# A change to a kernel

A Trainium2 kernel in raw Bass. Each change is traced through the code before it is run; then its result is given, and at the end why.

## The inputs

From the reference program:

~~~python
D_MODEL = 1024
BATCH = 1
SEQ = 256
DEPTH = 2
N_HEADS = 16
QK_NOPE_DIM = 64
QK_ROPE_DIM = 32
QK_DIM = QK_NOPE_DIM + QK_ROPE_DIM
V_HEAD_DIM = 64
Q_LORA_RANK = 384
KV_LORA_RANK = 256
ROPE_THETA = 10000.0
Q_BLOCK = 128
HYENA_WIDTH = 1024
HYENA_ORDER = 2
SHORT_CONV_WIDTH = 3
FILTER_EMB_DIM = 33
FILTER_HIDDEN = 64
DECAY_TARGET = 1e-2
FAST_DECAY_PCT = 0.3
SLOW_DECAY_PCT = 1.5
N_EXPERTS = 16
EC_CAPACITY_FACTOR = 2
EXPERT_FF = 1408
N_BRANCHES = 2
RMS_EPS = 1e-6
COL_Q = 0
COL_KV = COL_Q + Q_LORA_RANK
COL_KROPE = COL_KV + KV_LORA_RANK
COL_HYENA = COL_KROPE + QK_ROPE_DIM
COL_GATE = COL_HYENA + (HYENA_ORDER + 1) * HYENA_WIDTH
IN_COLS = COL_GATE + N_BRANCHES * D_MODEL
kernel_name = "hybrid_mla_hyena_ec_moe_encoder"
~~~

The reference program's inputs, by name, type and shape:

~~~text
x: float32 [1, 256, 1024]
norm1_w: float32 [2, 1024]
w_in: float32 [2, 1024, 5792]
q_a_norm_w: float32 [2, 384]
w_q_b: float32 [2, 384, 1536]
kv_a_norm_w: float32 [2, 256]
w_kv_b: float32 [2, 256, 2048]
q_norm_w: float32 [2, 96]
k_norm_w: float32 [2, 96]
short_conv_w: float32 [2, 3, 3072]
short_conv_b: float32 [2, 3072]
filt_w1: float32 [2, 33, 64]
filt_b1: float32 [2, 64]
filt_freq1: float32 [2, 64]
filt_w2: float32 [2, 64, 64]
filt_b2: float32 [2, 64]
filt_freq2: float32 [2, 64]
filt_w3: float32 [2, 64, 2048]
filt_skip: float32 [2, 2, 1024]
w_attn_branch: float32 [2, 1024, 1024]
w_hyena_branch: float32 [2, 1024, 1024]
w_out: float32 [2, 1024, 1024]
norm2_w: float32 [2, 1024]
router_w: float32 [2, 1024, 16]
expert_w_gate: float32 [2, 16, 1024, 1408]
expert_w_up: float32 [2, 16, 1024, 1408]
expert_w_down: float32 [2, 16, 1408, 1024]
~~~

## The kernel

This version passes the check below. Parts that the changes do not touch are left out, as marked.

~~~python
from contextlib import ExitStack
import concourse.bass as bass
from concourse import mybir
F32 = mybir.dt.float32
ALU = mybir.AluOpType
ACT = mybir.ActivationFunctionType
AX = mybir.AxisListType
ds = bass.ds
P = 128
D, S, DEPTH = 1024, 256, 2
SB, DB = S // P, D // P
NH, NOPE, ROPE, VD = 16, 64, 32, 64
QK = NOPE + ROPE
# ... lines 14 to 17 left out
LAT = QR + ROPE + KVR
# ... lines 19 to 23 left out
CT = P // CAP
FB = 3
FT = FB * P
NF_TILES = FF // P
TILES = [[FB * j + b for j in range(CT) if FB * j + b < NF_TILES] for b in range(FB)]
# ... lines 29 to 31 left out
HW = 512
QC = 256
HELD = 2
HELD_AT = 5 * FF + 2 * FT
CONST_AT = 4 * FF
EPS = 1e-6
FREE = 1
# ... lines 39 to 41 left out
RING = len(SLOT_AT)
ROWS_HOMES = 3
# ... lines 44 to 49 left out
GBU = 2 * SLOT - A_COLS
SPARE = 3584
REGION = 12 * 1024 + SPARE + DB * S + 3072
SCR = NF_TILES * D + A_COLS - REGION
UNIT_HOMES = ((4, 0, 1, 2, 3, 4, 0, 1, 2, 3, 4, 0, 1, 2, 5, 6, 7),
# ... lines 55 to 57 left out
def unit_loads(L, n):
    home = UNIT_HOMES[L][n]
    return UNIT_HOMES[0].count(home) * L + UNIT_HOMES[L][0:n + 1].count(home)
# ... lines 61 to 93 left out
def build(nc, x, vecs, fvecs, qkw_in, consts_in, decay_in, w_lat, w_q_b, units_in,
          filt12, filt3, filt3_next, w_ga, w_gbu, w_down, w_down_last, out):
    with ExitStack() as ctx:
# ... lines 97 to 101 left out
        region = sb("region", REGION + 24 * S)
# ... lines 103 to 106 left out
        xnT_t = sb("xnT", DB * S)
        uT_t = region[:, REGION:REGION + 24 * S]
# ... lines 109 to 115 left out
        def bank(b, n=512, off=0, rows=P, row0=0):
            return ps_t[row0:row0 + rows, b, off:off + n]
        ident = cst[:, C_ID:C_ID + P]
        x3 = xt[:, :].rearrange("p (b d) -> p b d", b=SB)
        xnT = xnT_t[:, :].rearrange("p (i s) -> p i s", i=DB)
        xn2 = xnT_t[:, :].rearrange("p (b d) -> p b d", b=SB)
        uT = uT_t[:, :].rearrange("p (c s) -> p c s", s=S)
        aT = aT_t[:, :].rearrange("p (i s) -> p i s", s=S)
        xw = R[:, 0:DB * S].rearrange("p (i s) -> p i s", i=DB)
        q_t = R[:, 0:SB * NH * QK].rearrange("p (b c) -> p b c", b=SB)
        k0 = SB * NH * QK
        k_t = R[:, k0:2 * k0].rearrange("p (b c) -> p b c", b=SB)
        q_nope, k_nope = (a[:, :, 0:NH * NOPE].rearrange("p b (h c) -> p b h c", h=NH) for a in (q_t, k_t))
        q_rope, k_rope = (a[:, :, NH * NOPE:NH * QK].rearrange("p b (h c) -> p b h c", h=NH) for a in (q_t, k_t))
        v_t = R[:, 2 * k0:2 * k0 + SB * D].rearrange("p (b c) -> p b c", b=SB)
# ... lines 131 to 133 left out
        h1T = (R[0:64, 10688:10688 + S], xnT_t[0:64, 960:960 + S])
        rr = (R[0:64, 10944:10944 + 768], xnT_t[0:64, 192:960])
        habs = (R[:, 10688:11712], xnT_t[:, 1024:2048])
# ... lines 137 to 146 left out
        hflt = ([W[:, i * 1024:(i + 1) * 1024].rearrange("p (b c) -> p b c", b=SB) for i in range(2)],
                [spec[1][:, 1, 0:SB, HW:D], xnT_t[:, 0:1024].rearrange("p (b c) -> p b c", b=SB)])
        terms = W[0:NK, 0:2048].rearrange("p (k c) -> p k c", k=4)
        yf = region[0:NK, 12 * 1024:12 * 1024 + 2048].rearrange("p (k c) -> p k c", k=4)
        gm_t = W[:, 1024:2048].rearrange("p (t c) -> p t c", t=2)
        ksq = aT_t[:, :].rearrange("p (b h c) -> p b h c", b=SB, h=NH)
# ... lines 153 to 158 stand in the diff
        gselT = uT_t[:, SCR + 2304:SCR + 2560]
        sil = uT_t[:, SCR + 2560:SCR + 2560 + FT]
        hid_e = sil
        pick = uT_t[:, SCR + 2560 + FT:SCR + 2816 + FT].rearrange("p (b c) -> p b c", b=SB)
        hT = late[:, 0:FT]
# ... lines 164 to 187 left out
        krB = uT_t[:, 2600:2664].rearrange("p (b t c) -> p b t c", b=SB, t=2)
        qsq = uT_t[:, 3072:6144].rearrange("p (b c) -> p b c", b=SB)
# ... lines 190 to 199 left out
        def unit(L, n):
            home = UNIT_HOMES[L][n]
            if home >= RING:
                return R[:, (home - RING) * UNIT:(home - RING + 1) * UNIT]
            return ring[:, SLOT_AT[home]:SLOT_AT[home] + UNIT]
        def unit8(L, n):
            return unit(L, n).rearrange("p (i c) -> p i c", i=DB)
# ... lines 207 to 214 left out
        names = """one_dve half_dve consts_in dft_in vec_in fvec_in qkw_in filt_in decay_in wqb_in filt3_in wgbu_in wga_third_in wga_last_in wu_tail_in out_done
        norm1_rms r_dve r2_dve xT_psum xw_dve xw_act r_psum xnT_dve lat_psum lat_rms lat_ready latT_psum latT_dve latT_act
        filt_psum arg_dve sin_act q_psum q_act kv_psum kv_dve ksq_act qkss_dve qkrms_act qw_pool kw_pool rqk_dve kr_pool qkw_scaled qk_ready
        proj_psum conv_act conv_dve
        qkT_psum qkT_act score_psum max_dve exp_act p_dve pT_psum pT_dve pv_psum oT_act
# ... lines 220 to 226 stand in the diff
        s = {n: sem(n) for n in names}
        x_in = [sem(f"x_in{t}") for t in range(SB)]
        wlat_in = [sem(f"wlat_in{k}") for k in range(2)]
        wd_in = [sem(f"wd_in{b}") for b in range(5)]
        wga_in = [sem(f"wga_in{i}") for i in range(2)]
        unit_in = [sem(f"unit_in{i}") for i in range(RING + ROWS_HOMES)]
        block = ctx.enter_context(nc.Block())
        @block.sync
        def _(sp):
            for L in range(DEPTH):
                def unit_is_used(n):
                    if n == 0:
                        sp.wait_ge(s["kv_psum"], (L + 1) * 8)
                    elif n < 7:
                        sp.wait_ge(s["proj_psum"], L * 24 + 4 * n)
                    elif n < 11:
                        sp.wait_ge(s["gate_psum"], L * 8 + (4 if n < 9 else 8))
# ... lines 244 to 250 stand in the diff
                else:
                    sp.wait_ge(s["h_dve"], (L + 1) * 4)
                sp.wait_ge(s["up_done"], L * E + FREE)
                for k in range(2):
                    cols = slice(DB * LAT // 2 * k, DB * LAT // 2 * (k + 1))
                    sp.dma_start(ring[:, M1AT + cols.start:M1AT + cols.stop], w_lat[L, :, cols]).then_inc(wlat_in[k], 16)
                def load_unit(n):
                    sp.dma_start(unit(L, n), units_in[L, n]).then_inc(unit_in[UNIT_HOMES[L][n]], 16)
# ... lines 259 to 267 left out
                sp.wait_ge(s["xs_dve"], L * NG * 4 + FREE)
                sp.dma_start(fvec[:, :], fvecs[L]).then_inc(s["fvec_in"], 16)
                if L > 0:
                    sp.wait_ge(s["o_psum"], L * E + FREE)
# ... lines 272 to 275 left out
                def load_gate_b_up(e):
                    cols = slice(0, HELD_AT if e == 1 else GBU)
                    if e == 1 and L == DEPTH - 1:
                        rest = slice(CONST_AT + C_TRI - C_F, HELD_AT)
                        cols = slice(0, CONST_AT)
                        sp.dma_start(wgbu[:, rest], w_gbu[L * E + e, :, rest]).then_inc(s["wu_const_in"], 16)
                    sp.dma_start(wgbu[:, cols], w_gbu[L * E + e, :, cols]).then_inc(s["wgbu_in"], 16)
                def load_gate_a_first(cols):
                    sp.dma_start(wg_a[0][:, cols], w_ga[L * E, :, cols]).then_inc(wga_in[0], 16)
                def load_gate_a_second(c0, c1):
                    cols = slice(c0 - NF_TILES * D, c1 - NF_TILES * D)
                    sp.dma_start(region[:, c0:c1], w_ga[L * E + 1, :, cols]).then_inc(wga_in[1], 16)
                def load_gate_a_third(cols, arrived):
                    sp.dma_start(wg_a[0][:, cols], w_ga[L * E + 2, :, cols]).then_inc(arrived, 16)
                def load_gate_a_last(cols, arrived):
                    sp.dma_start(wg_a[1][:, cols], w_ga[L * E + E - 1, :, cols]).then_inc(arrived, 16)
                def load_gate_b_up_last(e):
                    for cols, arrived in ((slice(0, (UP_TAIL - 1) * FF), "wgbu_in"), (slice((UP_TAIL - 1) * FF, GBU), "wu_tail_in")):
                        sp.dma_start(wgbu[:, cols], w_gbu[L * E + e, :, cols]).then_inc(s[arrived], 16)
                def load_down(e):
                    sp.dma_start(R[:, 0:NF_TILES * D], w_down[L * E + e]).then_inc(wd_in[0], 16)
                def load_down_block(e, b, arrived):
                    cols = slice(CT * D * b, CT * D * b + len(TILES[b]) * D)
                    sp.dma_start(R[:, cols], w_down[L * E + e, :, cols]).then_inc(arrived, 16)
                for n in UNIT_ORDER[L]:
                    home = UNIT_HOMES[L][n]
                    before = [m for m in range(n) if UNIT_HOMES[L][m] == home]
# ... lines 303 to 321 left out
                sp.wait_ge(s["merged_dve"], L * 8 + 3)
                load_gate_b_up(0)
                sp.wait_ge(s["merged_dve"], L * 8 + 6)
# ... lines 325 to 327 left out
                for b in range(FB):
                    unit_is_used(14 + b)
                    load_down_block(0, b, wd_in[0])
                    if b == 0:
                        sp.wait_ge(s["merged_dve"], (L + 1) * 8)
# ... lines 333 to 335 left out
                sp.wait_ge(s["lgT_psum"], (L + 1) * SB)
# ... lines 337 to 340 left out
                sp.wait_ge(s["xn2_act"], (L + 1) * SB)
# ... lines 342 to 344 left out
                for e in range(1, E):
                    if e == 1:
# ... lines 347 to 350 left out
                        load_gate_a_third(slice(6 * FF, A_COLS), wga_in[0])
# ... lines 352 to 354 left out
                    elif last_layer and e == E - 1:
                        load_gate_a_last(slice(2 * FF, A_COLS), wga_in[1])
                    sp.wait_ge(s["up_done"], L * E + e + FREE)
                    (load_gate_b_up if e < E - 1 else load_gate_b_up_last)(e)
                    if last_layer and e == E - 2:
                        sp.wait_ge(s["gate_a"], L * E + e)
                        load_gate_a_last(slice(0, 2 * FF), s["wga_last_in"])
                    sp.wait_ge(s["o_psum"], L * E + e + FREE)
# ... lines 363 to 367 left out
                    else:
                        for b, (c0, c1) in enumerate(((0, NF_TILES), (NF_TILES, 2 * NF_TILES), (2 * NF_TILES, 3 * NF_TILES),
                                                      (3 * NF_TILES, 4 * NF_TILES - 3), (4 * NF_TILES - 3, 4 * NF_TILES))):
                            cols = slice(c0 * QC, c1 * QC)
                            sp.dma_start(R[:, cols], w_down_last[L, :, cols]).then_inc(wd_in[b], 16)
            for k, cols in enumerate((slice(0, 2 * QC), slice(2 * QC, 3 * QC), slice(3 * QC, D))):
                sp.wait_ge(s["x_dve"], DEPTH * E * 4 + X_FREE - 2 + k)
                sp.dma_start(out[0, :, cols].rearrange("(b p) d -> p b d", p=P), x3[:, :, cols]).then_inc(s["out_done"], 16)
            sp.wait_ge(s["out_done"], 48)
        @block.gpsimd
        def _(pool):
            def sum_of_halves(L):
                for it in range(4):
                    pool.wait_ge(s["habs_act"], L * 4 + it + 1)
                    nc.gpsimd.tensor_tensor(habs[L][:, 0:HW], habs[L][:, 0:HW], habs[L][:, HW:2 * HW],
                                            ALU.add).then_inc(s["habs_pool"], 1)
            for L in range(DEPTH):
# ... lines 385 to 396 left out
                pool.drain()
                pool.wait_ge(s["rqk_dve"], L + 1)
                nc.gpsimd.tensor_tensor(
                    k_nope[:, 1], k_nope[:, 1],
                    rqk[:, 3 * NH:4 * NH].unsqueeze(2).to_broadcast([P, NH, NOPE]),
# ... lines 402 to 407 stand in the diff
        def _(pe):
            mm = nc.tensor.matmul
            tp = nc.tensor.transpose
            def unit_arrived(L, n):
                pe.wait_ge(unit_in[UNIT_HOMES[L][n]], 16 * unit_loads(L, n))
            for n in ("gate_done", "up_done", "o_psum"):
                pe.sem_inc(s[n], FREE)
            def unread(count):
                for _ in range(count):
                    mm(bank(7, S), late[:, 0:P], late[:, 0:S], start=True, stop=True)
            def filter_hidden(L, k):
                if k == 0:
                    pe.wait_ge(s["dft_in"], 16)
                    pe.wait_ge(s["filt_in"], 16 * (L + 1))
                    mm(bank(7, S), w12[L][0:33, 0:P], cst[0:33, C_FEAT:C_FEAT + S],
                       start=True, stop=True).then_inc(s["filt_psum"], 1)
                else:
                    pe.wait_ge(s["consts_in"], 16)
                    pe.wait_ge(s["sin_act"], 2 * L + 1)
                    mm(bank(7, S), w12[L][:, 64:64 + P], h1T[L], start=True, stop=True).then_inc(s["filt_psum"], 1)
            def filter_time(L, it):
# ... lines 429 to 434 left out
                for t in range(SB):
                    if L == 0:
                        k = slice(64 * t, 64 * (t + 1))
                        h, w = h2T[L][k], w3[L][k, n * D + c * HW:n * D + (c + 1) * HW]
                    else:
                        k = slice(64 * n, 64 * (n + 1))
                        h, w = h2T[L][k, t * P:(t + 1) * P], w3[L][k, c * HW:(c + 1) * HW]
                    m = mm(bank(t), h, w, start=True, stop=True)
# ... lines 443 to 446 left out
            def filter_spectrum(L, it, f, bank0):
# ... lines 448 to 450 left out
                for par in range(2):
                    m = mm(bank(bank0 + par, rows=NK), basis(par, f), hflt[L][it % 2][:, par], start=True, stop=True)
                m.then_inc(s["dft_psum"], 1)
            def filter_sum(L, it, b, off):
# ... lines 455 to 457 left out
                for j in range(4):
                    m = mm(bank(b, 1, off + j), habs[L][:, j * P:(j + 1) * P], ones, start=True, stop=True)
# ... lines 460 to 484 left out
            for L in range(DEPTH):
# ... lines 486 to 573 left out
                def next_gates():
# ... lines 575 to 578 left out
                    if i >= 2 and g == 0:
                        pe.wait_ge(s["sig_act"], L * 8 + i)
                    gate_product(i, g, bank(7 if i else 2, S, g * S))
                def gate_product(i, g, dst):
# ... lines 583 to 585 left out
                    if g == 1:
                        m.then_inc(s["gate_psum"], 1)
# ... lines 588 to 655 left out
                def z_transposed(it):
# ... lines 657 to 661 left out
                    if it >= 2:
                        pe.wait_ge(s["b_dve"], L * 8 + 2 * it)
                        pe.wait_ge(s["post_dve"], L * 4 + it - 1 + FREE)
# ... lines 665 to 668 left out
                def to_spectrum(it):
                    n, c = it // 2, it % 2
                    pe.wait_ge(s["z_act"], L * 4 + max(it + 1, 2))
                    if it == 0:
                        pe.wait_ge(s["sig_act"], L * 8 + 1)
# ... lines 674 to 680 left out
                def from_spectrum(it):
                    pe.wait_ge(s["yf_dve"], L * 4 + it + 1)
                    if it >= 1:
                        pe.wait_ge(s["post_dve"], L * 4 + it - 1 + FREE + 1)
# ... lines 685 to 692 left out
                def branch(i, g):
# ... lines 694 to 699 left out
                    elif i < 2:
                        pe.wait_ge(s["post_dve"], (L + 1) * 4 + FREE)
                    elif g == 0:
                        pe.wait_ge(s["merged_dve"], L * 8 + i - 1)
                    for k in range(DB):
                        m = mm(bank(2 * (i % 2) + 1, S, g * S), unit8(L, n)[:, k, j * P:(j + 1) * P],
                               (uT if g else aT)[:, k], start=k == 0, stop=k == DB - 1)
                    if g == 1:
                        m.then_inc(s["branch_psum"], 1)
                def own_filter(it):
# ... lines 710 to 713 left out
                    if it == 0:
                        pe.wait_ge(s["sig_act"], 1)
# ... lines 716 to 753 left out
                from_spectrum(3)
                branch(1, 0)
                branch(0, 1)
                branch(1, 1)
# ... lines 758 to 806 stand in the diff
                def held(k):
                    t, c = k // 2, k % 2
                    return mm(bank(4 + k), ident, x3[:, t, c * HW:(c + 1) * HW], start=True, stop=False)
                held(0)
                pe.wait_ge(s["aff_dve"], (L + 1) * SB)
                for t in range(SB):
                    m = tp(bank(0, P, t * P, rows=E), aff[:, t], ident)
# ... lines 814 to 825 left out
                mm(bank(0, SB * E, S), tri, picked, start=True, stop=False)
                mm(bank(0, E, S + E), ones.to_broadcast([P, P]), picked[:, 0:E], start=False,
                   stop=True).then_inc(s["rank_psum"], 1)
                def group(g, last):
                    pe.wait_ge(s["pick_dve"], L * NG + g + 1)
                    pe.wait_ge(s["xn2_act"], (L + 1) * SB)
                    pe.wait_ge(s["o_act"], L * E + g * GROUP + FREE)
                    pe.wait_ge(s["o_dve"], L * E + g * GROUP + FREE)
                    def picked_rows(b):
                        if b >= 2:
                            pe.wait_ge(s["xs_dve"], 4 * (L * NG + g) + b - 1 + FREE)
                        for i in (2 * b, 2 * b + 1):
                            for t in range(SB):
                                m = mm(bank(b % 2, P, (i % 2) * P), xn2[:, t, i * P:(i + 1) * P], pick[:, t],
# ... lines 840 to 846 left out
                    for q in range(GROUP):
                        e = g * GROUP + q
                        n = L * E + e
                        def product(b, w, i):
                            for j in range(CT):
                                row, c0 = w[i], j * FT
                                if b == 3 and e == 1 and i >= DB - 2 and (i == DB - 1 or j >= 2):
                                    row, c0 = xt, (i - 1) * FF - HELD_AT + j * FT
                                elif b == 3 and e == 1 and i == DB - 3 and j < 3 and L == DEPTH - 1:
                                    row, c0 = cst, C_F + j * FT
                                m = mm(bank(b, QW[j], rows=CAP, row0=CAP * j), xs[:, i, q * CAP:(q + 1) * CAP],
                                       row[:, c0:c0 + QW[j]], start=i == 0, stop=i == DB - 1)
                            return m
# ... lines 860 to 871 left out
                        pe.wait_ge(s["sil_act"], n + FREE)
                        for i in range(DB):
# ... lines 874 to 876 left out
                            if q == 0 and i % 2 == 0:
                                pe.wait_ge(s["xs_dve"], 4 * (L * NG + g) + i // 2 + 1 + FREE)
# ... lines 879 to 884 left out
                        pe.wait_ge(s["hid_dve"], n + FREE)
                        product(3, wu[home], 0).then_inc(s["gate_a"], 1)
# ... lines 887 to 904 left out
                        pe.wait_ge(s["hid_dve"], n + 1 + FREE)
# ... lines 906 to 914 left out
                        pe.wait_ge(s["o_act"], n + FREE)
                        pe.wait_ge(s["o_dve"], n + FREE)
# ... lines 917 to 931 left out
                        for k in range(4):
                            t, c = k // 2, k % 2
                            if k == 0:
                                pe.wait_ge(s["o_act"], n + 1 + FREE)
                            if k == 1:
                                pe.wait_ge(s["o_dve"], n + 1 + FREE)
# ... lines 938 to 948 left out
                def last_output(n):
# ... lines 950 to 987 left out
                    pe.wait_ge(s["o_dve"], n + 1 + FREE)
                    quarter_to_tokens(2)
                    pe.wait_ge(s["o_act"], n + 1 + FREE)
# ... lines 991 to 996 left out
        def _(act):
# ... lines 998 to 1009 left out
            for n in ("sil_act", "o_act"):
                act.sem_inc(s[n], FREE)
            for L in range(DEPTH):
# ... lines 1013 to 1032 left out
                act.drain()
# ... lines 1034 to 1071 left out
                act.drain()
# ... lines 1073 to 1108 left out
                def head_pair(g):
                    act.wait_ge(s["pv_psum"], L * (NH // 2) + g + 1)
                    af(aT[:, g], bank(7, S), ACT.Copy).then_inc(s["oT_act"], 1)
# ... lines 1112 to 1132 left out
                def sigmoids(i, dst, b):
                    act.wait_ge(s["gate_psum"], L * 8 + i + 1)
                    af(dst, bank(b), ACT.Sigmoid).then_inc(s["sig_act"], 1)
# ... lines 1136 to 1141 left out
                def odd_z(it):
                    if it >= 1:
                        act.wait_ge(s["prod_dve"], L * 4 + it)
                    for f in range(2):
                        act.wait_ge(s["zf_psum"], L * 8 + 2 * it + f + 1)
                        af(ab[:, 2 + f], bank(2 * f + 1, rows=NK), ACT.Copy).then_inc(s["odd_act"], 1)
# ... lines 1148 to 1162 left out
                odd_z(2)
                sigmoids(4, sg[4], 7)
                z_out(3)
                sigmoids(5, sg[5], 7)
                odd_z(3)
# ... lines 1168 to 1174 stand in the diff
                def mean_of_first(t):
                    af(n2[:, 2 + t:3 + t], n2[:, t:t + 1], ACT.Identity, bias=eps, scale=1.0 / D)
                    act.drain()
                def root(t):
# ... lines 1179 to 1185 stand in the diff
                    m.then_inc(s["xn2T_act"], 1)
                def normed(t):
                    act.wait_ge(s["n2_dve"], L * SB + t + 1)
                    af(xn2[:, t], x3[:, t], ACT.Copy, scale=n2[:, t:t + 1]).then_inc(s["xn2_act"], 1)
                load_sqrt_table()
                squares(0, 0)
                act.wait_ge(s["fvec_in"], 16 * (L + 1))
# ... lines 1193 to 1200 stand in the diff
                scaled_copies(1, 1)
                squares(1, 1)
                root(1)
                scaled_copies(1, 3)
                for t in range(SB):
                    act.wait_ge(s["lmax_dve"], L * SB + t + 1)
                    af(aff[:, t], bank(5 + t, E, t * E), ACT.Exp, bias=lmax[:, t:t + 1],
                       scale=n2[:, t:t + 1], accum_out=lmax[:, 2 + t:3 + t]).then_inc(s["lexp_act"], 1)
# ... lines 1209 to 1217 left out
                def expert(e, last, ahead=(), held=False):
                    n = L * E + e
                    act.wait_ge(s["gate_done"], n + 1 + FREE)
                    act.wait_ge(s["hid_dve"], n + FREE)
                    af(sil[:, 0:2 * P], bank(2, 2 * P), ACT.Silu)
                    af(sil[0:ROWS_LAST, 2 * P:FT], bank(2, P, 2 * P, rows=ROWS_LAST),
# ... lines 1224 to 1234 left out
                    if last:
# ... lines 1236 to 1239 left out
                        act.wait_ge(s["o_psum"], n + 1 + FREE)
                        af(o_sb[:, 3 * QC:D], bank(4, QC), ACT.Copy).then_inc(s["o_act"], 1)
                    else:
                        act.wait_ge(s["o_psum"], n + 1 + FREE)
# ... lines 1244 to 1250 left out
                else:
                    act.wait_ge(s["post_dve"], (L + 1) * 4 + FREE)
# ... lines 1253 to 1261 left out
        def _(dve):
            tt, ts, stt = nc.vector.tensor_tensor, nc.vector.tensor_scalar, nc.vector.scalar_tensor_tensor
            recip, copy, reduce = nc.vector.reciprocal, nc.vector.tensor_copy, nc.vector.tensor_reduce
            def conv(L, b):
# ... lines 1266 to 1270 left out
                dve.drain()
                stt(uT[:, ch, 0:S - 1], bank(pb, S - 1, 1), vec[:, V_CW + 48 + ch:V_CW + 49 + ch],
                    uT[:, ch, 0:S - 1], ALU.mult, ALU.add).then_inc(s["conv_dve"], 1)
            def sine_argument(L, k):
# ... lines 1275 to 1278 left out
                dve.drain()
                ts(turns, a, 1.0 / TWO_PI, ROUND, ALU.mult, ALU.add)
                dve.drain()
                ts(turns, turns, ROUND, None, ALU.subtract)
                dve.drain()
                src = a
                for part in TWO_PI_PARTS:
                    stt(rest, turns, -part, src, ALU.mult, ALU.add)
                    dve.drain()
# ... lines 1288 to 1300 left out
            def filter_parts(L, it, banks, sums):
                n, c = it // 2, it % 2
                cs = slice(c * HW, (c + 1) * HW)
                for f in range(2):
# ... lines 1305 to 1307 left out
                    tt(odd, even, odd, ALU.subtract).then_inc(s["spec_dve"], 1)
# ... lines 1309 to 1311 left out
                dve.drain()
                recip(hinv[:, k:k + 4], hsum[:, k:k + 4])
                tt(hskip[:, k:k + 4], hsum[:, k:k + 4], vec[:, V_SKIP + k:V_SKIP + k + 4], ALU.mult)
                dve.drain()
# ... lines 1316 to 1325 left out
            def rope(T, A, B, cos, sin, swap=None):
# ... lines 1327 to 1329 left out
                dve.drain()
# ... lines 1331 to 1334 left out
            for n in ("post_dve", "xs_dve", "hid_dve", "o_dve"):
                dve.sem_inc(s[n], FREE)
            dve.sem_inc(s["x_dve"], X_FREE)
            for L in range(DEPTH):
# ... lines 1339 to 1345 left out
                dve.drain()
# ... lines 1347 to 1355 left out
                dve.drain()
                lr_kt = lr[:, 0:4].rearrange("p (k t) -> p k t", t=SB)
                tt(lr_kt, lr_kt, n1[:, 0:2].unsqueeze(1).to_broadcast([P, 2, SB]), ALU.mult)
                dve.drain()
# ... lines 1360 to 1376 left out
                dve.drain()
                tt(qkw[:, QK:QK + NOPE], qkw[:, QK:QK + NOPE], qkw[:, 0:NOPE], ALU.mult).then_inc(s["qkw_scaled"], 1)
# ... lines 1379 to 1384 left out
                dve.drain()
                reduce(kss, krA2, AX.X, ALU.add)
                dve.drain()
# ... lines 1388 to 1413 left out
                dve.drain()
# ... lines 1415 to 1419 left out
                def rotated_q(t):
# ... lines 1421 to 1424 left out
                    dve.drain()
# ... lines 1426 to 1428 left out
                dve.drain()
# ... lines 1430 to 1442 left out
                def largest_scores(G, pair):
                    for hd in (2 * pair, 2 * pair + 1):
                        reduce(smax[:, hd], bank(3 + hd).rearrange("p (t k) -> p t k", t=SB), AX.X, ALU.max, negate=True)
                    dve.drain()
# ... lines 1447 to 1449 left out
                def probabilities(G, hd):
# ... lines 1451 to 1453 left out
                    dve.drain()
# ... lines 1455 to 1485 left out
                def sums(it):
                    dve.drain()
                    for f in range(2):
# ... lines 1489 to 1491 left out
                        tt(odd, even, odd, ALU.subtract).then_inc(s["b_dve"], 1)
                def products(it):
# ... lines 1494 to 1497 left out
                    dve.drain()
                    tt(terms[:, :], ab[:, :], filt, ALU.mult)
                    dve.drain()
                    for f in range(2):
                        tt(ab_f[f], ab_f[f], filt_f[1 - f], ALU.mult)
                    dve.drain()
                    tt(terms_f[0], terms_f[0], terms_f[1], ALU.subtract)
                    dve.drain()
                    tt(terms_f[1], ab_f[0], ab_f[1], ALU.add).then_inc(s["prod_dve"], 1)
                def spectrum(it):
                    dve.drain()
                    if it >= 1:
                        dve.wait_ge(s["y_psum"], L * 8 + 2 * it)
                    for par, op in enumerate((ALU.add, ALU.subtract)):
                        m = tt(yf[:, 2 * par:2 * par + 2], terms[:, 0:2], terms[:, 2:4], op)
                    m.then_inc(s["yf_dve"], 1)
                def gate_z(it):
                    n, c = it // 2, it % 2
                    for jj in range(2):
                        dve.wait_ge(s["y_psum"], L * 8 + 2 * it + jj + 1)
                        b0 = 4 * c + 2 * jj
                        for r in range(2):
                            k = n * DB + b0 + r
                            in_time = uT[:, b0 + r].rearrange("p (m two) -> p m two", two=2)
                            stt(in_time, in_time, hskip[:, k:k + 1],
                                bank(5 + jj, S, r * S).rearrange("p (two m) -> p m two", two=2), ALU.mult, ALU.add)
                        dve.drain()
# ... lines 1525 to 1528 left out
                    m.then_inc(s["post_dve"], 1)
                sums(0)
                products(0)
# ... lines 1532 to 1534 left out
                products(1)
# ... lines 1536 to 1538 left out
                products(2)
                spectrum(2)
                sums(3)
                products(3)
                gate_z(2)
                spectrum(3)
                gate_z(3)
                for i in range(DB):
                    dve.wait_ge(s["sig_act"], L * 8 + i + 1)
                    dve.wait_ge(s["branch_psum"], L * 8 + i + 1)
                    gm = gm_t[:, i % 2]
# ... lines 1550 to 1562 stand in the diff
                    m.then_inc(s["xn2T_dve"], 1)
                def logits_by_k(t):
                    dve.wait_ge(s["lgT_psum"], L * SB + t + 1)
                    copy(lgT[:, t * P:(t + 1) * P], bank(4, P, t * P)).then_inc(s["lgT_dve"], 1)
                def inverse_norm(t):
                    dve.wait_ge(s["norm2_rms"], L * SB + t + 1)
                    recip(n2[:, t:t + 1], n2[:, 2 + t:3 + t]).then_inc(s["n2_dve"], 1)
                def largest(t):
                    dve.wait_ge(s["lg_psum"], L * SB + t + 1)
                    reduce(lmax[:, t:t + 1], bank(5 + t, E, t * E), AX.X, ALU.max, negate=True)
                    dve.drain()
                    tt(lmax[:, t:t + 1], lmax[:, t:t + 1], n2[:, t:t + 1], ALU.mult).then_inc(s["lmax_dve"], 1)
                def affinities(t):
                    dve.wait_ge(s["lexp_act"], L * SB + t + 1)
# ... lines 1577 to 1593 stand in the diff
                largest(1)
                affinities(0)
                affinities(1)
                dve.wait_ge(s["affT_psum"], L + 1)
                left = bank(0, S, rows=E)
                for _ in range(CAP // 8):
                    nc.vector.max(top8, left)
                    dve.drain()
                    m = nc.vector.match_replace(work, top8, left, -1.0)
                    dve.drain()
                    left = work
# ... lines 1605 to 1608 left out
                dve.drain()
                tt(pos_flat, picked, bank(0, SB * E, S), ALU.mult)
                dve.drain()
                def group(g, last, first=False):
                    for t in range(SB):
                        m = tt(pick[:, t].rearrange("p (q c) -> p q c", q=GROUP),
# ... lines 1615 to 1618 left out
                    for b in range(4):
                        dve.wait_ge(s["xs_psum"], 4 * (L * NG + g) + b + 1)
                        tt(xs[:, 2 * b:2 * b + 2], bank(b % 2, S).rearrange("p (i c) -> p i c", i=2),
                               fvec[:, W_N2 + 2 * b:W_N2 + 2 * b + 2].unsqueeze(2).to_broadcast([P, 2, P]),
                               ALU.mult).then_inc(s["xs_dve"], 1)
                    for q in range(GROUP):
# ... lines 1625 to 1632 left out
                        dve.wait_ge(s["sil_act"], n + 1 + FREE)
                        dve.wait_ge(s["up_done"], n + 1 + FREE)
                        tt(hid_e[:, 0:2 * P], sil[:, 0:2 * P], bank(3, 2 * P), ALU.mult)
                        tt(hid_e[0:ROWS_LAST, 2 * P:FT], sil[0:ROWS_LAST, 2 * P:FT],
                           bank(3, P, 2 * P, rows=ROWS_LAST), ALU.mult).then_inc(s["hid_dve"], 1)
# ... lines 1638 to 1645 left out
                        dve.wait_ge(s["o_psum"], n + 1 + FREE)
                        copy(o_sb[:, 512:1024], bank(1)).then_inc(s["o_dve"], 1)
                        for k in range(4):
# ... lines 1649 to 1652 left out
                            xc = x3[:, t, c * 512:(c + 1) * 512]
                            if held:
                                copy(xc, bank(4 + k)).then_inc(s["x_dve"], HELD)
                            else:
                                tt(xc, xc, bank(6 + k % 2), ALU.add).then_inc(s["x_dve"], 1)
                def last_output(n):
                    def added(c):
                        dve.wait_ge(s["y2_psum"], n * 4 + c + 1)
                        xc = x3[:, :, c * QC:(c + 1) * QC]
                        tt(xc, xc, bank(6 + c % 2).rearrange("p (t c) -> p t c", t=SB), ALU.add).then_inc(s["x_dve"], 1)
# ... lines 1663 to 1710 left out
def kernel(**inputs):
# ... lines 1712 to 1715 left out
    def cols(v):
# ... lines 1717 to 1739 left out
    def half(w, c0):
# ... lines 1741 to 1774 left out
~~~

## The check

Each version is built for the chip and then run in the instruction-level simulator with its race detector on. The run must end, and the outputs must be finite and agree with the reference within bounds. A version can fail by a data race, a semaphore race, a deadlock, NaN or inf, wrong values, a read of memory that it has not written, or a refusal by the build. The simulator fills memory that was never written with NaN and refuses most reads of bytes that still belong to an earlier tile.

## Change 1, to the kernel above

~~~diff
--- before.py
+++ after.py
@@ -153,6 +153,7 @@
         rpA = uT_t[:, 3072:3584].rearrange("p (h t c) -> p h t c", h=NH, t=2)
         rpB = uT_t[:, 3584:4096].rearrange("p (h t c) -> p h t c", h=NH, t=2)
         mT = uT_t[:, 2048:4096].rearrange("p (i s) -> p i s", s=S)
+        wsum = (xnT_t[:, 0:4 * HW], uT_t[:, 4096:4096 + 4 * HW])
         xs = uT_t[:, SCR:SCR + 1024].rearrange("p (i c) -> p i c", i=DB)
         o_sb = uT_t[:, SCR + 1024:SCR + 2048]
         gsel = uT_t[:, SCR + 2048:SCR + 2304].rearrange("p (b c) -> p b c", b=SB)
@@ -220,7 +221,7 @@
         f3_psum h_dve habs_act habs_pool dft_psum hsum_psum hodd_act spec_dve
         zT_psum z_act zf_psum odd_act b_dve prod_dve yf_dve y_psum post_dve
         gate_psum branch_psum sig_act merged_dve
-        wout_psum xmid_dve n2_dve norm2_rms xn2_act xn2T_psum xn2T_dve xn2T_act lgT_psum lgT_dve lg_psum lmax_dve lexp_act
+        tok_sum_dve w_sum_pool wout_psum xmid_dve n2_dve norm2_rms xn2_act xn2T_psum xn2T_dve xn2T_act lgT_psum lgT_dve lg_psum lmax_dve lexp_act
         aff_dve affT_psum left_dve leftT_psum picked_dve rank_psum x_held_psum wu_x_in wu_const_in
         pick_dve xs_psum xs_dve gsel_dve gselT_psum gselT_act gate_rows gate_a gate_done up_done sil_act hid_dve hT_psum hT_dve
         o_quarter_psum o_psum o_act o_first_act o_dve o_second_dve y2_psum x_dve""".split()
@@ -244,7 +245,7 @@
                     elif n < 15:
                         sp.wait_ge(s["branch_psum"], L * 8 + (4 if n < 13 else 8))
                     else:
-                        sp.wait_ge(s["wout_psum"], L * 4 + (3 if n == 15 else 4))
+                        sp.wait_ge(s["wout_psum"], L * 7 + (6 if n == 15 else 7))
                 if L == 0:
                     for t in range(SB):
                         sp.dma_start(x3[:, t], x[0, t * P:(t + 1) * P]).then_inc(x_in[t], 16)
@@ -402,6 +403,23 @@
                     ALU.mult).then_inc(s["kr_pool"], 1)
                 if L == 0:
                     sum_of_halves(0)
+                left, right = unit(L, 15), unit(L, 16)
+                k_first, k_second = slice(0, 4 * HW), slice(4 * HW, 8 * HW)
+                for n in (15, 16):
+                    pool.wait_ge(unit_in[UNIT_HOMES[L][n]], 16 * unit_loads(L, n))
+                pool.wait_ge(s["gate_psum"], (L + 1) * 8)
+                nc.gpsimd.tensor_tensor(wsum[0], left[:, k_first], right[:, k_first],
+                                        ALU.subtract).then_inc(s["w_sum_pool"], 1)
+                pool.wait_ge(s["post_dve"], (L + 1) * 4 + FREE)
+                pool.drain()
+                nc.gpsimd.tensor_tensor(wsum[1], left[:, k_second], wsum[0],
+                                        ALU.subtract).then_inc(s["w_sum_pool"], 1)
+                nc.gpsimd.tensor_tensor(left[:, k_first], left[:, k_second], left[:, k_first],
+                                        ALU.subtract).then_inc(s["w_sum_pool"], 1)
+                pool.drain()
+                pool.wait_ge(s["wout_psum"], L * 7 + 2)
+                nc.gpsimd.tensor_tensor(right[:, k_second], right[:, k_second], wsum[1],
+                                        ALU.subtract).then_inc(s["w_sum_pool"], 1)
                 if L < DEPTH - 1:
                     sum_of_halves(L + 1)
         @block.tensor
@@ -758,49 +776,74 @@
                 for i in range(2, DB):
                     branch(i, 0)
                     branch(i, 1)
-                def w_out(t, c, k0, k1):
-                    if t == 0 and k0 == 0:
-                        unit_arrived(L, 15 + c)
+                def product(b, rows, cols, k0=0, k1=4):
                     for k in range(k0, k1):
-                        if t == 0 and c == 0 and k == DB - 1:
-                            pe.wait_ge(s["merged_dve"], (L + 1) * 8)
-                        m = mm(bank(4 + 2 * t + c), mT[:, k, t * P:(t + 1) * P], unit8(L, 15 + c)[:, k],
-                               start=k == 0, stop=k == DB - 1)
-                    if k1 == DB:
+                        m = mm(bank(b), rows[:, k], cols[:, k * HW:(k + 1) * HW],
+                               start=k == 0, stop=k == 3)
+                    if k1 == 4:
                         m.then_inc(s["wout_psum"], 1)
+                def rows_of(a, half, t):
+                    return a[:, 4 * half:4 * half + 4, t * P:(t + 1) * P]
+                def w_rows(n, half):
+                    return unit(L, n)[:, 4 * HW * half:4 * HW * (half + 1)]
+                def w_sum_ready(k):
+                    pe.wait_ge(s["w_sum_pool"], L * 4 + k)
+                def tok_sum_ready(k):
+                    pe.wait_ge(s["tok_sum_dve"], L * 4 + k)
+                def added(k):
+                    pe.wait_ge(s["xmid_dve"], L * 14 + k)
                 def x_transposed(t, c):
-                    pe.wait_ge(s["xmid_dve"], L * 4 + 2 * t + c + 1)
+                    added(((11, 5), (12, 14))[t][c])
                     for b in (2 * c, 2 * c + 1):
                         for i in (2 * b, 2 * b + 1):
                             m = tp(bank(b, P, i % 2 * S + t * P), x3[:, t, i * P:(i + 1) * P], ident)
                         m.then_inc(s["xn2T_psum"], 1)
                 def logits_by_k(t):
-                    for i in range(DB):
-                        if i % 4 == 0:
-                            pe.wait_ge(s["xn2T_dve"], 4 * L + 2 * t + 1 + i // 4)
-                            pe.wait_ge(s["xn2T_act"], 4 * L + 2 * t + 1 + i // 4)
+                    for n in range(DB):
+                        i = (n + 4 * (1 - t)) % DB
+                        if n % 4 == 0:
+                            pe.wait_ge(s["xn2T_dve"], 4 * L + 2 * t + 1 + n // 4)
+                            pe.wait_ge(s["xn2T_act"], 4 * L + 2 * t + 1 + n // 4)
                         m = mm(bank(4, P, t * P, rows=EP, row0=EP * (i % 4)),
                                fvec[:, W_RT + i * EP:W_RT + (i + 1) * EP], aT[:, i, t * P:(t + 1) * P],
-                               start=i < 4, stop=i >= 4)
+                               start=n < 4, stop=n >= 4)
                     m.then_inc(s["lgT_psum"], 1)
                 def logits(t):
                     pe.wait_ge(s["lgT_dve"], 2 * L + t + 1)
                     mm(bank(5 + t, E, t * E), lgT[:, t * P:(t + 1) * P], cst[:, C_SUM:C_SUM + E],
                        start=True, stop=True).then_inc(s["lg_psum"], 1)
-                pe.wait_ge(s["merged_dve"], L * 8 + 7)
+                unit_arrived(L, 16)
+                unit_arrived(L, 15)
+                pe.wait_ge(s["sig_act"], (L + 1) * 8)
+                pe.wait_ge(s["merged_dve"], L * 8 + 4)
+                product(7, rows_of(mT, 0, 0), w_rows(16, 0))
+                pe.wait_ge(s["merged_dve"], (L + 1) * 8)
+                product(5, rows_of(mT, 1, 0), w_rows(16, 1))
+                tok_sum_ready(1)
+                w_sum_ready(1)
+                product(6, rows_of(aT, 0, 0), wsum[0])
+                tok_sum_ready(2)
+                w_sum_ready(2)
+                product(4, rows_of(aT, 1, 0), wsum[1])
+                tok_sum_ready(3)
+                added(4)
+                product(7, rows_of(aT, 1, 1), w_rows(15, 1))
                 pe.wait_ge(s["consts_in"], 16)
-                w_out(0, 0, 0, DB)
-                w_out(0, 1, 0, DB)
-                w_out(1, 0, 0, DB)
+                x_transposed(0, 1)
+                tok_sum_ready(4)
+                w_sum_ready(3)
+                added(5)
+                product(5, rows_of(aT, 0, 1), w_rows(15, 0))
                 x_transposed(0, 0)
-                x_transposed(0, 1)
-                w_out(1, 1, 0, 3)
+                w_sum_ready(4)
+                added(7)
+                product(6, rows_of(mT, 1, 1), w_rows(16, 1), 0, 2)
                 pe.wait_ge(s["fvec_in"], 16 * (L + 1))
                 logits_by_k(0)
                 x_transposed(1, 0)
-                w_out(1, 1, 3, 6)
+                product(6, rows_of(mT, 1, 1), w_rows(16, 1), 2, 3)
                 logits(0)
-                w_out(1, 1, 6, DB)
+                product(6, rows_of(mT, 1, 1), w_rows(16, 1), 3, 4)
                 x_transposed(1, 1)
                 logits_by_k(1)
                 logits(1)
@@ -1168,7 +1211,7 @@
                 for i in range(6, DB):
                     sigmoids(i, sg[i], 7)
                 def squares(t, c):
-                    act.wait_ge(s["xmid_dve"], L * 4 + 2 * t + c + 1)
+                    act.wait_ge(s["xmid_dve"], L * 14 + ((11, 11), (12, 14))[t][c])
                     af(xnT_t[:, D + c * HW:D + (c + 1) * HW], x3[:, t, c * HW:(c + 1) * HW], ACT.Square,
                        accum_out=(n2, n2b)[c][:, t:t + 1])
                     act.drain()
@@ -1179,7 +1222,7 @@
                     af(n2[:, 2 + t:3 + t], n2b[:, t:t + 1], ACT.Sqrt, bias=n2[:, 2 + t:3 + t],
                        scale=1.0 / D).then_inc(s["norm2_rms"], 1)
                 def scaled_copies(t, b):
-                    act.wait_ge(s["xn2T_psum"], L * 8 + 4 * t + b + 1)
+                    act.wait_ge(s["xn2T_psum"], L * 8 + 4 * t + (b + 2 * (1 - t)) % 4 + 1)
                     for i in (2 * b, 2 * b + 1):
                         m = af(aT[:, i, t * P:(t + 1) * P], bank(b, P, (i % 2) * S + t * P), ACT.Copy,
                                scale=fvec[:, W_N2 + i:W_N2 + i + 1])
@@ -1193,8 +1236,8 @@
                 mean_of_first(0)
                 squares(0, 1)
                 root(0)
+                scaled_copies(0, 3)
                 scaled_copies(0, 1)
-                scaled_copies(0, 3)
                 normed(0)
                 squares(1, 0)
                 mean_of_first(1)
@@ -1550,13 +1593,16 @@
                     tt(gm, sg[i], bank(2 * (i % 2) + 1), ALU.mult)
                     dve.drain()
                     tt(mT[:, i], gm[:, 0:S], gm[:, S:2 * S], ALU.add).then_inc(s["merged_dve"], 1)
-                def x_mid(k):
-                    t, c = k // 2, k % 2
-                    dve.wait_ge(s["wout_psum"], L * 4 + k + 1)
+                def rows_of(a, half, t):
+                    return a[:, 4 * half:4 * half + 4, t * P:(t + 1) * P]
+                def token_sum(out, a, b, op):
+                    tt(out, a, b, op).then_inc(s["tok_sum_dve"], 1)
+                def x_add(t, c, b, products):
+                    dve.wait_ge(s["wout_psum"], L * 7 + products)
                     xc = x3[:, t, c * 512:(c + 1) * 512]
-                    tt(xc, xc, bank(4 + k), ALU.add).then_inc(s["xmid_dve"], 1)
+                    tt(xc, xc, bank(b), ALU.add).then_inc(s["xmid_dve"], 1)
                 def scaled_copies(t, b):
-                    dve.wait_ge(s["xn2T_psum"], L * 8 + 4 * t + b + 1)
+                    dve.wait_ge(s["xn2T_psum"], L * 8 + 4 * t + (b + 2 * (1 - t)) % 4 + 1)
                     for i in (2 * b, 2 * b + 1):
                         m = ts(aT[:, i, t * P:(t + 1) * P], bank(b, P, (i % 2) * S + t * P),
                                fvec[:, W_N2 + i:W_N2 + i + 1], None, ALU.mult)
@@ -1577,17 +1623,30 @@
                     recip(lmax[:, 2 + t:3 + t], lmax[:, 2 + t:3 + t])
                     dve.drain()
                     ts(aff[:, t], aff[:, t], lmax[:, 2 + t:3 + t], None, ALU.mult).then_inc(s["aff_dve"], 1)
+                dve.drain()
+                token_sum(rows_of(aT, 0, 0), rows_of(mT, 0, 1), rows_of(mT, 1, 1), ALU.add)
+                dve.drain()
+                token_sum(rows_of(aT, 1, 0), rows_of(aT, 0, 0), rows_of(mT, 0, 0), ALU.subtract)
+                for t, c in ((0, 1), (0, 0), (1, 0), (1, 1)):
+                    x_add(t, c, 7, 1)
+                token_sum(rows_of(aT, 1, 1), rows_of(mT, 1, 0), rows_of(aT, 1, 0), ALU.subtract)
+                token_sum(rows_of(aT, 0, 1), rows_of(mT, 0, 0), rows_of(mT, 0, 1), ALU.subtract)
+                x_add(0, 1, 5, 2)
+                x_add(0, 0, 6, 3)
+                x_add(1, 0, 6, 3)
+                for t, c in ((0, 0), (1, 0), (1, 1)):
+                    x_add(t, c, 4, 4)
+                x_add(0, 0, 7, 5)
                 dve.wait_ge(s["fvec_in"], 16 * (L + 1))
-                x_mid(0)
-                x_mid(1)
-                x_mid(2)
+                scaled_copies(0, 2)
+                x_add(1, 0, 5, 6)
                 scaled_copies(0, 0)
-                scaled_copies(0, 2)
+                x_add(1, 1, 5, 6)
                 inverse_norm(0)
                 logits_by_k(0)
                 scaled_copies(1, 0)
                 largest(0)
-                x_mid(3)
+                x_add(1, 1, 6, 7)
                 scaled_copies(1, 2)
                 inverse_norm(1)
                 logits_by_k(1)
~~~

### Trace

1. Hunks in order.
 - `wsum`: two views of 2048 columns, `xnT_t[:, 0:2048]` and `uT_t[:, 4096:6144]`.
 - Names: semaphores `tok_sum_dve` and `w_sum_pool`.
 - SP: `wout_psum` waits become `L * 7 + 6` and `L * 7 + 7`.
 - Pool: four subtractions on units 15 and 16 and `wsum`.
 - PE: eight-step products become seven half products in banks 7,5,6,4,7,5,6; transposes and logits are reordered.
 - ACT: `squares` uses `L * 14`; `scaled_copies` gets a new index and order.
 - DVE: `token_sum` four times into aT, `x_add` eleven more or less in place of four `x_mid`.

2. Counts. The `x_add` calls number 4 (bank 7), 1 (bank 5), 2 (bank 6), 3 (bank 4), 1 (bank 7), 2 (bank 5), 1 (bank 6): 14, matching `L * 14`. This corrects "eleven more or less". Seven products have k1 = 4 once each, matching `L * 7`. Pool and token sums are 4 each, matching `L * 4`.

3. Is the algebra right? Let A11, A12 be token block 0 with K halves 0 and 1, and A21, A22 block 1. Left holds B11 over B21, right B12 over B22.
 - Pool: T1 = B11-B12; T2 = B21-T1; left first becomes T3 = B21-B11; right second becomes B22-T2.
 - DVE: S1 = A21+A22; S2 = S1-A11; S4 = A12-S2; S3 = A11-A21.
 - Products: P1 = A11·B12, P2 = A12·B22, P5 = S1·T1, P6 = S2·T2, P3 = S4·B21, P7 = S3·T3, P4' = A22·(B22-T2).
 - Block (0,1) gets P1+P2, which is right. Block (0,0) gets P1+P5+P6+P3. P1+P6 = A11·B12 + (S1-A11)(B21-T1); adding S1·T1 gives A11·B12+S1·B21-A11·B21+A11·T1 = A11·B11+(S1-A11)·B21; adding (A12-S2)·B21 leaves A11·B11+A12·B21. Right.
 - Block (1,0) adds P5 and P7 instead: A11·B11+S2·B21+(A11-A21)(B21-B11) = A21·B11+A22·B21. Right.
 - Block (1,1) gets P1+P6+P7+P4'. P1+P6+P7 is block (1,0) minus S1·T1, so A21·B12+A22·(B21-T1) = A21·B12+A22·T2, and P4' turns that into A21·B12+A22·B22. Right.

4. Do PE reads get the intended weight version? P2 reads the old right second half; Pool overwrites it after `pool.wait_ge(s["wout_psum"], L * 7 + 2)`. P3 reads left second, never overwritten. P7 reads T3 after `w_sum_ready(3)`. P4' follows `w_sum_ready(4)`. T1 to T2 on Pool has `pool.drain()` between, and so has T2 to the fourth subtraction. The third subtraction overwrites what the first read, across a drain. These are closed. Elementwise operands on one partition stay on one Q7 core.

5. Who owns `xnT_t` when T1 lands? Gate products read it; Pool waits `gate_psum` at (L+1)*8, after the last of them in PE order. Later, `squares` writes columns 1024 to 2047. It waits for xmid 11, which needs P3, issued after P5 and P6, and P6 needed w_sum 2, so both readers of T1 are finished. `normed(0)` comes later still. `habs[1]` is in the same columns, but that filter work reuses xnT after xn2 occupies it.

6. Who owns uT 4096:6144? `gate_z` reads the upper channels; `post_dve` (L+1)*4+FREE covers all four. mT ends at 4096. SCR is 11264+12672-20992 = 2944, so sil starts at 5504 and pick at 5888, both written in the expert phase. Gate weights loaded to `region` end at uT 2944. The homes of sg, lgT and small tiles are in left-out lines and cannot be judged.

7. aT as scratch: is attention output still read? DVE passes `branch_psum` 8 before merged 8, so every branch matmul is complete. S1 follows a drain after the last mT write, and S2 another. Overwrites by `scaled_copies`: t=0, i 4..7 replaces S2, read by P6 and token sum 3; x_transposed(0,1) is issued behind P3, which waited tok_sum 3. i 0..3 replaces S1 behind x_transposed(0,0). t=1 copies come after P3 and P7. Closed.

8. PSUM banks. P1 in bank 7 waits `sig_act` (L+1)*8. P3 there waits added(4), after four reads. P7 in bank 5 waits added(5). P4' in bank 6 waits added(7), after the sixth and seventh adds. Bank 4 is taken by `logits_by_k(0)` only after x_transposed(0,0) waited 11, past the three bank-4 adds. `logits(0)` takes bank 5 after lgT_dve, which DVE issues after adds 12 and 13. `logits(1)` takes bank 6 after x_transposed(1,1) waited 14. The split group in bank 6 shares the bank with nobody.

9. Transposes. Final values: (0,1) at 5, (0,0) at 11, (1,0) at 12, (1,1) at 14, equal to both tables. For t=0, counts 1,2 are banks 2,3 and 3,4 are banks 0,1; `(b + 2 * (1 - t)) % 4 + 1` gives b=2:1, 3:2, 0:3, 1:4. DVE copies 2 then 0, ACT 3 then 1, and logits read i 4..7 then 0..3. x_transposed(1,0) reuses banks 0,1 after logits_by_k(0) waited for both copies from each engine.

10. Does anything cycle? DVE add 11 needs P3, which needs tok 3 and xmid 4. scaled_copies(0,2) needs x_transposed(0,1), issued ahead of P7. Add 12 needs P7. inverse_norm(0) needs root(0), after xmid 11. largest(0) needs logits(0), issued before the last quarter of P4'. Add 14 then needs P4', and ACT squares(1,1) comes after. Pool waits only on gates, post, unit loads and wout 2. SP reloads homes of 15 and 16 at wout 6 and 7, after every reader. No cycle.

11. Same-engine read after write on DVE: adds 6, 7, 8, 9 are (0,0),(1,0),(0,0),(1,0), with no drain. Does add 8 read stale x3? One vector instruction always lies between writer and reader. The Trainium skill's vector page says an unfenced successor may read stale data, and that one intervening DVE op removed that in measurement. S4 reads S2 after four adds. So no stale value is expected, though whether the race detector accepts distance two is not shown; this remains the main doubt.

12. Rounding: the products stay fp32 with a few more additions, a small growth; a changed top-capacity choice is possible but unlikely.

13. Weighing: no certain fault found. The riskiest new access is Pool's in-place change of right second, closed by the wait on `wout_psum` `L * 7 + 2`. Residual risk is a race on undrained x3 adds or an unseen tenant of uT 4096:6144. The forecast is a pass.

Verdict before the run: it passes the check (chance of passing: 77 in 100).

### Result

The version failed with a data race.

~~~text
RaceCondition: Single-core race (core 0)
READ(region) without proper synchronization with prior op WRITE(region) which is DVE instruction #344, but this READ is only synchronized with DVE instructions through #343.
Prior Instruction I-8126 : DVE TensorTensor out=[dt.float32@region_set+16896:[[27136, 128], [256, 4], [1, 128]]] in=[dt.float32@region_set+15872:[[27136, 128], [256, 4], [1, 128]], dt.float32@region_set+23040:[[27136, 128], [256, 4], [1, 128]]] op=AluOpType.subtract  update:S[tok_sum_dve]++1
Current Instruction I-8135 : DVE TensorTensor out=[dt.float32@region_set+17024:[[27136, 128], [256, 4], [1, 128]]] in=[dt.float32@region_set+24064:[[27136, 128], [256, 4], [1, 128]], dt.float32@region_set+16896:[[27136, 128], [256, 4], [1, 128]]] op=AluOpType.subtract  update:S[tok_sum_dve]++1
~~~

## Trying a fix

The prior write, I-8126 (DVE #344), is the second `token_sum`: it writes S2 to `rows_of(aT, 1, 0)` at 16896. I-8135 is the third, reading S2 there and writing 17024. Between them stand only the four `x_add` calls on bank 7. Their wait for `L * 7 + 1` follows P1, which waited on no token sum, so DVE is ordered only through #343. Step 11 raised the distance doubt but let it go. A repair must order DVE after its own write: a drain before the changed line's third `token_sum`, which also covers adds 1 to 4. The same slip recurs where add 8 reads add 6, add 9 reads add 7, add 11 reads add 8, and add 12 reads add 9; two more drains serve. Add 14 follows the drain in `largest(0)`.

~~~diff
--- before.py
+++ after.py
@@ -1630,4 +1630,5 @@
                 for t, c in ((0, 1), (0, 0), (1, 0), (1, 1)):
                     x_add(t, c, 7, 1)
+                dve.drain()
                 token_sum(rows_of(aT, 1, 1), rows_of(mT, 1, 0), rows_of(aT, 1, 0), ALU.subtract)
                 token_sum(rows_of(aT, 0, 1), rows_of(mT, 0, 0), rows_of(mT, 0, 1), ALU.subtract)
@@ -1635,6 +1636,8 @@
                 x_add(0, 0, 6, 3)
                 x_add(1, 0, 6, 3)
+                dve.drain()
                 for t, c in ((0, 0), (1, 0), (1, 1)):
                     x_add(t, c, 4, 4)
+                dve.drain()
                 x_add(0, 0, 7, 5)
                 dve.wait_ge(s["fvec_in"], 16 * (L + 1))
~~~

The first drain orders S2 and adds 1 to 4 before token sum 3 and adds 5 to 7; the second orders adds 6 and 7 before 8 and 9; the third orders adds 8 to 10 before 11 to 13. No count changes and a drain waits only on DVE's own earlier work, so no cycle arises. What remains is a hidden race over `wsum[1]` or another tenant in left-out lines; a pass is likely. Chance of passing: 85 in 100.

The patched version passed the check.

The pass bears out that the first drain removes the reported race, and no further fault showed. Real order is added, so the fault is cured and the change is kept whole. The second and third drains stand before x3 updates that had no order, but no run tested either alone. The patched version was not run on a chip.

## Why change 1 failed

For this detector, program order within DVE is not synchronization; the message shows it with four DVE instructions between. A read of an earlier result needs a drain, or a wait whose increment descends from the writer. Before the change each `x_mid(k)` updated its own part of x3 once, so these sums had no such pair.

On a chip, the vector page measured stale same-engine reads and found that one intervening DVE op removed them; four stand here. By that measurement only the checker objects. The page also says AWS's compiler still wants a semaphore. This kernel on a chip: not run.

The trace in hindsight. Step 11 reached the place: "S4 reads S2 after four adds". It then took from the chip measurement that no stale value is expected, and left open whether the race detector accepts "distance two", though this pair has four instructions between. What `wout_psum` at `L * 7 + 1` orders was never traced.

The printed kernel drains between adjacent dependent DVE instructions: `largest` drains between its `reduce` into lmax and the `tt` that reads it. That shows same-engine order is not relied on there, though it does not settle what the detector accepts at a distance.

The same step listed the x3 adds only from add 6 to add 9. Add 5 reads what add 1 wrote, and product 2 depends on no `xmid_dve`; neither does product 4, on which adds 8 and 9 wait. Add 11 reads what add 8 wrote, and product 5 waits only for xmid 4. These pairs were not run to a message; the patched version puts a drain inside each.

Step 7 says "Closed" after checking overwrites of S2 but not the third sum's read of it. Step 9 calls the final values equal to both tables, but `squares` waits for 11 at (0,1), not 5; that is harmless. Step 13's "no certain fault found" follows from the missed pairs. The counts of step 2 and the algebra of step 3 hold.

To carry over. When a DVE instruction reads what an earlier DVE instruction wrote, in place or not, check for each such read that a drain, or a wait whose increment descends from the writer, stands between; intervening DVE instructions may spare the chip but do not satisfy this race detector.
